# A change to a kernel

A Trainium2 kernel in Tile for eight cores. Each change is traced through the code before it is run; then its result is given, and at the end why.

## The inputs

From the reference program:

~~~python
D_MODEL = 1024
BATCH = 1
SEQ = 256
DEPTH = 1
N_META = 16
LEAD = 128
N_PAD = LEAD - N_META
M_HEADS = 4
M_HEAD_DIM = D_MODEL // M_HEADS
M_INNER = M_HEADS * M_HEAD_DIM
CONV_W = 4
CHUNK = 64
F_BIAS_LO = 3.0
F_BIAS_HI = 6.0
A_HEADS = 8
A_HEAD_DIM = D_MODEL // (2 * A_HEADS)
A_VDIM = 2 * A_HEAD_DIM
A_INNER = A_HEADS * A_VDIM
Q_BLOCK = 128
N_EXPERTS = 16
N_GROUPS = 4
EXPERTS_PER_GROUP = N_EXPERTS // N_GROUPS
TOP_K = 2
D_EXPERT = D_MODEL
DN_ALPHA = (2 * DEPTH) ** 0.25
DN_BETA = (8 * DEPTH) ** -0.25
LN_EPS = 1e-5
NEG = -1e30
SPLITS = (M_INNER, M_INNER, M_HEADS, M_HEADS, A_INNER, A_INNER, A_INNER, D_MODEL, D_MODEL)
D_IN = 7176
kernel_name = 'hybrid_mlstm_diffattn_groupmoe_block'
~~~

The reference program's inputs, by name, type and shape, before any split over the cores:

~~~text
x: bfloat16 [1, 256, 1024]
meta_tokens: bfloat16 [16, 1024]
ln_in_g: bfloat16 [1024]
ln_in_b: bfloat16 [1024]
w_in: bfloat16 [1, 1024, 7176]
conv_w: bfloat16 [1, 4, 1024]
conv_b: bfloat16 [1, 1024]
wq_m: bfloat16 [1, 4, 256, 256]
wk_m: bfloat16 [1, 4, 256, 256]
wv_m: bfloat16 [1, 4, 256, 256]
b_i: bfloat16 [1, 4]
b_f: bfloat16 [1, 4]
m_norm_g: bfloat16 [1, 1024]
lam_q1: bfloat16 [1, 64]
lam_k1: bfloat16 [1, 64]
lam_q2: bfloat16 [1, 64]
lam_k2: bfloat16 [1, 64]
a_norm_g: bfloat16 [1, 128]
w_branch_m: bfloat16 [1, 1024, 1024]
w_branch_a: bfloat16 [1, 1024, 1024]
w_out: bfloat16 [1, 1024, 1024]
ln1_g: bfloat16 [1, 1024]
ln1_b: bfloat16 [1, 1024]
ln2_g: bfloat16 [1, 1024]
ln2_b: bfloat16 [1, 1024]
w_router: bfloat16 [1024, 16]
router_bias: bfloat16 [16]
w_gate_e: bfloat16 [1, 16, 1024, 1024]
w_up_e: bfloat16 [1, 16, 1024, 1024]
w_down_e: bfloat16 [1, 16, 1024, 1024]
~~~

## The kernel

This version passes the check below. Parts that the changes do not touch are left out, as marked.

~~~python
# ... lines 1 to 5 stand in the diff
AF = mybir.ActivationFunctionType
OP = mybir.AluOpType
AX = mybir.AxisListType
CORES = ("core_a", "core_b", "hbm")
HEADS = ("core_a", "core_b")
G8 = [list(range(8))]
ALPHA = 2.0 ** 0.25
EPS = 1e-5
CAP = 64
LAM0 = 0.8 - 0.6
NEG = -1e30
DEPTH = 4
HOLD = {17: "ym", 22: "part", 27: "h1", 30: "cm"}
def input_shard_spec():
    return {
# ... lines 21 to 30 left out
        "w_out": (None, CORES, None),
        "w_gate_e": (None, CORES, None, None),
        "w_up_e": (None, CORES, None, None),
        "w_down_e": (None, CORES, None, None),
    }
def kernel(tc, ins, outs):
    nc = tc.nc
# ... lines 38 to 57 stand in the diff
        def tl(name, shape, dt=F, tag=None):
            return sb.tile([128, *shape], dt, name=name, tag=tag or name)
        def warm(n, width=128):
            wb = bank("wb")
            for _ in range(n):
                T.matmul(wb[:, :width], lhsT=ones16[:, :128], rhs=ones16[:, :width], start=True, stop=True)
        sync = mybir.DependencyInfo(mybir.DependencyClass.Sync, mybir.DependencyReason.DATA)
        def after(inst, dep):
            tc.add_manual_dep(inst.ins, dep.ins.name, sync, reason="load order")
        win = ins["w_in"][0]
        def wload(name, n, start):
            t = tl(name, [8, n], BF, tag=name)
            Y.dma_start(out=t[:], in_=win[:, bass.ds(start, n)].rearrange("(k p) n -> p k n", p=128))
            return t
        ones16 = tl("ones16", [272], H)
        V.memset(ones16[:], 1.0)
        prow = sb.tile([16, 128], BF, name="prow")
        prow2 = sb.tile([16, 128], BF, name="prow2")
        V.memset(prow2[:], 0.0)
        xt = tl("xt", [2, 1024], BF, tag="xt")
        x3 = ins["x"][0].rearrange("(t p) d -> p t d", p=128)
        Y.dma_start(out=xt[:, 0], in_=x3[:, 0])
# ... lines 80 to 104 stand in the diff
        Y.dma_start(out=w8[:], in_=win[:, 2048:2056].rearrange("(k p) n -> p k n", p=128))
        wva = tl("wva", [8, 130], BF)
        Y.dma_start(
            out=wva[:, :, 0:128],
            in_=win[:, bass.ds(pid * 128 + 4104, 128)].rearrange("(k p) n -> p k n", p=128),
        )
        wka = wload("wka", 128, pid * 128 + 3080)
        wqa = wload("wqa", 128, pid * 128 + 2056)
        def hload(name):
            t = tl(name, [2, 256], BF)
            Y.dma_start(out=t[:], in_=ins[name][0, 0].rearrange("(i p) e -> p i e", p=128))
            return t
        wk, wq, wv = hload("wk_m"), hload("wq_m"), hload("wv_m")
        wo = wload("wo", 256, head * 256 + 1024)
        wga = wload("wga", 128, pid * 128 + 5128)
        wgb = wload("wgb", 128, pid * 128 + 6152)
        wba = tl("wba", [8, 128], BF)
        Y.dma_start(out=wba[:], in_=ins["w_branch_a"][0].rearrange("(p k) n -> p k n", p=128))
        wbm = tl("wbm", [8, 128], BF)
        Y.dma_start(out=wbm[:].rearrange("p (m j) n -> p m (j n)", j=2), in_=ins["w_branch_m"][0].rearrange("(m p j) n -> p m (j n)", p=128, j=2))
        wout = tl("wout", [1024], BF)
        chunks = [Y.dma_start(out=wout[:], in_=ins["w_out"][0])]
        we = {nm: [tl(f"{nm}{e}", [8, 1024], BF) for e in range(2)] for nm in ("w_gate_e", "w_up_e", "w_down_e")}
        held = {}
        def chunk(out, in_):
            d = Y.dma_start(out=out, in_=in_)
            n = len(chunks)
            if n in HOLD:
                held[HOLD[n]] = d
            if len(chunks) >= DEPTH:
                after(d, chunks[-DEPTH])
            chunks.append(d)
        for e in range(2):
# ... lines 138 to 149 stand in the diff
        epst = tl("epst", [1])
        V.memset(epst[:], EPS)
        epsr = sb.tile([1, 130], F, name="epsr")
        V.memset(epsr[:, 0:128], 1.0)
        V.memset(epsr[:, 128:129], 0.0)
        V.memset(epsr[:, 129:130], EPS)
        mh = tl("mh", [4])
# ... lines 157 to 163 stand in the diff
        V.memset(nb2[:], 0.0)
        xm = tl("xm", [2, 275], H)
        V.memset(xm[:, :, 0:3], 0.0)
        vm = tl("vm", [3, 257], H)
        V.memset(vm[:, :, 256:257], 1.0)
        sel = tl("sel", [1024], BF)
        V.memset(sel[:], 0.0)
        def prsqrt(out, var, n, scale=1.0):
            ve = tl(out.tensor.name + "_ve", [4])
            V.tensor_scalar(ve[:, :n], var, scale, EPS, OP.mult, OP.add)
            P.tensor_tensor(out, ve[:, :n], mh[:, :n], OP.pow)
# ... lines 175 to 177 left out
        bif = tl("bif", [2], BF)
        cbrow = sb.tile([1, 256], BF, name="cbrow")
# ... lines 180 to 187 left out
        warm(44)
        for c in range(2):
            V.bn_stats(st[:, c], xt[:, 0, c * 512 : c * 512 + 512])
        V.bn_aggr(mv[:], st[:].rearrange("p c s -> p (c s)"))
        prsqrt(rs0[:], mv[:, 1:2], 1)
        P.dma_start(out=bif[:, 0:1], in_=ins["b_i"][:, :].to_broadcast([128, 1]))
        P.dma_start(out=bif[:, 1:2], in_=ins["b_f"][:, :].to_broadcast([128, 1]))
# ... lines 195 to 203 stand in the diff
        ms6, ms2 = tl("ms6", [6]), tl("ms2", [2])
        V.bn_stats(ms6[:], xme[:])
        V.bn_aggr(ms2[:], ms6[:])
        V.scalar_tensor_tensor(ms2[:, 1:2], ms2[:, 0:1], ms2[:, 0:1], ms2[:, 1:2], OP.mult, OP.add)
        pps = bank("pps", H)
        ppsb = pps[:].bitcast(BF)
        T.transpose(ppsb[:, :16], prow[:], idb[:16, :16])
        mp = bank("mp")
        T.matmul(mp[:, :2], lhsT=a48s[:, 128:256], rhs=ms2[:], start=True, stop=True)
        pcol = tl("pcol", [32])
        V.tensor_scalar(xn[:, 0], xt[:, 0], mv[:, 0:1], rs0[:], OP.subtract, OP.mult)
        V.tensor_copy(out=pcol[:, 0:16], in_=ppsb[:, :16])
        mm2, mvv = tl("mm2", [2]), tl("mvv", [1])
        V.tensor_copy(out=mm2[:], in_=mp[:, :2])
        V.scalar_tensor_tensor(mvv[:], mm2[:, 0:1], mm2[:, 0:1], mm2[:, 1:2], OP.mult, OP.subtract)
        tps = [bank(f"tp{k}", H) for k in range(4)]
        for k in range(8):
            T.transpose(tps[k // 2][:, (k % 2) * 256 : (k % 2) * 256 + 128], xn[:, 0, k * 128 : k * 128 + 128], id16)
        warm(12)
        T.transpose(ppsb[:, 16:32], prow2[:], idb[:16, :16])
        hT = tl("hT", [8, 272], H)
        def evac(eng, k, t):
            src = tps[k // 2][:, (k % 2) * 256 + t * 128 : (k % 2) * 256 + t * 128 + 128]
            dst = hT[:, k, 16 + t * 128 : 144 + t * 128]
            if eng is S:
                S.activation(dst, src, AF.Identity, bias=pcol[:, 8 + k : 9 + k], scale=pcol[:, k : k + 1])
            else:
                V.tensor_scalar(dst, src, pcol[:, k : k + 1], pcol[:, 8 + k : 9 + k], OP.mult, OP.add)
        m1x, nv1, rs1, mrs = tl("m1x", [2]), tl("nv1", [1]), tl("rs1", [1]), tl("mrs", [1])
        V.tensor_scalar(m1x[:], sx[:], 1.0 / 1024, None, OP.mult)
        V.scalar_tensor_tensor(nv1[:], m1x[:, 0:1], m1x[:, 0:1], m1x[:, 1:2], OP.mult, OP.subtract)
# ... lines 235 to 240 left out
        V.tensor_scalar(xn[:, 1], xt[:, 1], m1x[:, 0:1], rs1[:], OP.subtract, OP.mult)
        V.tensor_scalar(xnm[:], xme[:], mm2[:, 0:1], mrs[:], OP.subtract, OP.mult)
        for k in (5, 6, 7):
            evac(S, k, 0)
        V.tensor_copy(out=pcol[:, 16:32], in_=ppsb[:, 16:32])
        for k in (3, 4):
            evac(V, k, 0)
        for k in range(8):
# ... lines 249 to 255 stand in the diff
            evac(S, k, 1)
        mtv = mt[:, :128].rearrange("p (i k) -> p k i", k=8)
# ... lines 258 to 263 stand in the diff
            out=wva[:, :, 128:130],
            in_=w8[:].rearrange("p k (g h) -> p k g h", g=2)[:, :, :, bass.ds(head, 1)].rearrange("p k g h -> p k (g h)"),
        )
        P.tensor_copy(out=mgc[:], in_=mgb[:])
        hTo = tl("hTo", [8, 128], H)
        P.tensor_copy(out=hTo[:], in_=hT[:, :, bass.ds(half * 128 + 16, 128)])
        wr = tl("wr", [8, 16], BF)
# ... lines 271 to 288 stand in the diff
        for j in range(2):
            xp = bank("xp")
# ... lines 291 to 299 stand in the diff
            for k in range(8):
                T.matmul(vp[:n, :130], lhsT=hT[:, k, o : o + n], rhs=wva[:, k], start=k == 0, stop=k == 7)
            V.tensor_tensor(zt[:n, t], vp[:n, 128:130], bif[:n], OP.add)
            if t == 2:
                zabs, zmin = tl("zabs", [3]), tl("zmin", [3])
                V.scalar_tensor_tensor(zabs[:], zt[:, :, 1], -1.0, zt[:, :, 1], OP.mult, OP.min)
                V.tensor_scalar(zmin[:], zt[:, :, 1], 0.0, None, OP.min)
                ez, lz = tl("ez", [3]), tl("lz", [3])
                S.activation(ez[:], zabs[:], AF.Exp)
                S.activation(lz[:], ez[:], AF.Ln, bias=1.0)
            S.copy(out=va[:n, t], in_=vp[:n, :128])
        gates = tl("gates", [2, 3])
        V.tensor_copy(out=gates[:, 0], in_=zt[:, :, 0])
        V.tensor_tensor(gates[:, 1], lz[:], zmin[:], OP.subtract)
# ... lines 314 to 319 stand in the diff
            T.matmul(kap[:, :272], lhsT=wka[:, k], rhs=hT[:, k], start=k == 0, stop=k == 7)
        qaT = tl("qaT", [256], H)
        kaT = tl("kaT", [272], H)
        V.tensor_copy(out=kaT[:], in_=kap[:, :272])
        gbc = bank("gbc")
        gcol = bank("gcol")
        first = True
        for t, o, n in TOK:
            for z in range(2):
                T.matmul(
                    gbc[:, o:272], lhsT=ghl[:n, z, 1, t : t + 1].to_broadcast([n, 128]), rhs=tri[:n, 0 : 272 - o],
# ... lines 331 to 333 left out
                T.matmul(
                    gbc[:, o : o + n], lhsT=ghl[:n, z, 0, t : t + 1].to_broadcast([n, 128]), rhs=id16[:n, :n],
                    start=False, stop=t == 2 and z == 1, skip_group_check=True,
                )
        for t, o, n in TOK:
            for t2, o2, n2 in TOK[: t + 1]:
                lt = tri[:n2, 0:n] if t2 == t else tri[:n2, 128 : 128 + n]
                T.matmul(gcol[:n, 2 * t : 2 * t + 2], lhsT=lt, rhs=ghl[:n2, :, 1, t2], start=t2 == 0, stop=t2 == t)
        nbc = tl("nbc", [272])
        V.tensor_tensor_scan(nbc[:], gbc[:, :272], zer[:], 0.0, OP.max, OP.add)
        V.tensor_copy(out=nb2[:16, 0], in_=gcol[:16, 0:2])
        V.tensor_copy(out=nb2[:, 1:3].rearrange("p a b -> p (a b)"), in_=gcol[:, 2:6])
        nB = tl("nB", [3])
        V.tensor_tensor(nB[:], nb2[:, :, 0], nb2[:, :, 1], OP.add)
        Gc = tl("Gc", [3])
        V.tensor_tensor(Gc[:], nB[:], gates[:, 0], OP.add)
        nown = tl("nown", [128])
        V.tensor_copy(out=nown[:], in_=nbc[:, bass.ds(half * 128 + 16, 128)])
        earg = tl("earg", [2, 128])
        V.tensor_tensor(
            earg[:],
            m3[:, bass.ds(half * 128, 256)].rearrange("p (a b) -> p a b", a=2),
# ... lines 356 to 362 stand in the diff
        qap = bank("qap")
        for k in range(8):
            T.matmul(qap[:, :256], lhsT=wqa[:, k], rhs=hT[:, k, 16:272], start=k == 0, stop=k == 7)
        S.mul(qaT[:], qap[:, :256], 0.125)
        S.activation(ET[:16, 0], nown[:16], AF.Exp, bias=Gc[:16, 0:1], scale=-1.0)
# ... lines 368 to 374 stand in the diff
            cp = bank("cp")
            for tap in range(4):
                T.matmul(cp[:, :272], lhsT=dw[:, tap * 2 + j], rhs=xm[:, j, tap : tap + 272], start=tap == 0, stop=False)
            T.matmul(cp[:, :272], lhsT=cbrow[:, j * 128 : j * 128 + 128], rhs=ones16[0:1, :], start=False, stop=True)
            th = tl(f"th{j}", [272])
            S.activation(th[:], cp[:, :272], AF.Tanh, scale=0.5)
            cps.append((cp, th))
        def silu(j):
            cp, th = cps[j]
            V.scalar_tensor_tensor(xc[:, j], th[:], 1.0, cp[:, :272], OP.add, OP.mult)
        att, sss = [], []
        def scores(t):
            L = 144 + 128 * t
            nm, ax, sm = tl(f"nm{t}", [2]), tl(f"ax{t}", [2, 272], H), tl(f"sm{t}", [2])
            for z in range(2):
# ... lines 390 to 394 left out
                T.matmul(s_[:, L - 128 : L], lhsT=idb[:], rhs=maskd, start=False, stop=True, skip_group_check=True)
                V.tensor_reduce(nm[:, z : z + 1], s_[:, :L], AX.X, OP.max, negate=True)
                sss.append(s_)
            att.append((ax, sm, nm))
        def exps(t):
            L = 144 + 128 * t
            ax, sm, nm = att[t]
            for z in range(2):
                S.activation(ax[:, z, :L], sss[2 * t + z][:, :L], AF.Exp, bias=nm[:, z : z + 1], accum_out=sm[:, z : z + 1])
        conv(0)
        scores(0)
        exps(0)
# ... lines 407 to 415 stand in the diff
        kps = []
        for j in range(2):
            kp = bank("kp")
            for i in range(2):
                T.matmul(kp[:, :272], lhsT=wk[:, i, j * 128 : j * 128 + 128], rhs=xc[:, i], start=i == 0, stop=i == 1)
            kps.append(kp)
# ... lines 422 to 428 left out
        for k in range(8):
            T.matmul(op_[:, :256], lhsT=hTo[:, k], rhs=wo[:, k], start=k == 0, stop=k == 7)
        to = tl("to", [256])
        S.mul(kT[:, 0], kps[0][:, :272], 0.5 / 16)
        V.tensor_scalar(kT[:, 1], kps[1][:, :272], 0.5 / 16, None, OP.mult)
# ... lines 434 to 438 left out
        def diag(t):
# ... lines 440 to 442 left out
            V.tensor_scalar(dg[:, 0], id16, rc[:, 0:1], None, OP.mult)
            V.tensor_scalar(dg[:, 1], id16, rc[:, 1:2], nlam[:], OP.mult, OP.mult)
            dgs.append(dg)
        ats = []
        def weights_t(t):
            at = tl(f"at{t}", [3, 128], H)
            ap_, am_ = bank("ap"), bank("am")
            for kt, o, n in TOK[: t + 2]:
                for z in range(2):
                    dst = ap_[:, kt * 128 - 128 : kt * 128] if kt else am_[:16, :128]
                    T.matmul(
                        dst, lhsT=att[t][0][:, z, o : o + n], rhs=dgs[t][:, z],
# ... lines 455 to 457 left out
            S.copy(out=at[:, 1 : t + 2].rearrange("p a b -> p (a b)"), in_=ap_[:, : 128 * (t + 1)])
# ... lines 459 to 471 left out
        for t, o, n in TOK:
            for j in range(2):
                T.matmul(sp[:n, t * 128 : t * 128 + 128], lhsT=kT[:, j, o : o + n], rhs=qT[:, j], start=j == 0, stop=j == 1)
# ... lines 475 to 479 left out
        for t, o, n in TOK:
# ... lines 481 to 483 left out
            (V.tensor_copy if t == 1 else S.copy)(out=vm[:n, t, :256], in_=vp[:n, :256])
        weights_t(0)
        weights_t(1)
        V.tensor_tensor_reduce(junk[:], nown[:], id16, 1.0, 0.0, OP.mult, OP.add, ncol[:])
        V.tensor_copy(out=nBo[:], in_=nB[:, bass.ds(half + 1, 1)])
# ... lines 489 to 504 left out
        V.scalar_tensor_tensor(u[:], to[:], 1.0, np_[:, :256], OP.add, OP.mult)
        V.tensor_copy(out=dn[:], in_=np_[:, 256:257])
# ... lines 507 to 509 left out
        for t in range(2):
            V.tensor_scalar(dgo[:, t], id16, ops[t][:], 1.0 - LAM0, OP.mult, OP.mult)
# ... lines 512 to 515 left out
        V.tensor_scalar(yaT[:], ytp[:, :256], pcol[:, 26:27], None, OP.mult)
        V.bn_aggr(umv[:], ust[:])
        V.scalar_tensor_tensor(dn[:], dn[:], dn[:], umv[:, 1:2], OP.mult, OP.add)
        gate(wga)
        eaf = ea[:].rearrange("p k f -> p (k f)")
        inc = cc.remote_dma_broadcast_einops(
            eaf, yaT[:], remote_sem=cc.sems[0], repeat="R (i u) f -> S (R i) (u f)", sizes=dict(i=16, u=8)
# ... lines 523 to 529 stand in the diff
        tp = bank("ymp", H)
        for j in range(2):
            T.transpose(tp[:, j * 128 : j * 128 + 128], ym[:, j::2], id16)
        for j in range(2):
            ymt_op = V.tensor_scalar(
                ymT[:, j * 128 : j * 128 + 128], tp[:, j * 128 : j * 128 + 128], mgc[:, j : j + 1], None, OP.mult
            )
        after(held["ym"], ymt_op)
        inc = cc.remote_dma_broadcast_einops(em[:], ymT[:], remote_sem=cc.sems[1], repeat="R p f -> S p R f")
        cc.wait_inc(cc.sems[1], inc, acquire=[em[:]])
        cc1.__exit__(None, None, None)
        V.tensor_copy(out=sel[:, bass.ds(pid * 128, 128)], in_=idb[:])
        hc = tl("hc", [256], H)
        V.tensor_scalar(hc[:], hT[:, bass.ds(pid, 1), 16:272].rearrange("p a b -> p (a b)"), 2.0 * ALPHA, None, OP.mult)
        wps = []
        for t in range(2):
            for c in range(2):
                wp = bank("wp")
                T.matmul(wp[:], lhsT=hc[:, t * 128 : t * 128 + 128], rhs=sel[:, c * 512 : c * 512 + 512], start=True, stop=False)
                wps.append(wp)
# ... lines 550 to 552 left out
        m2 = tl("m2", [256])
        V.scalar_tensor_tensor(m2[:], tg[:, 1], 1.0, pa[:, :256], OP.add, OP.mult)
        pm = bank("pm")
        for k in range(8):
            m, j = k // 2, k % 2
            T.matmul(
                pm[:, :256].rearrange("p (a b) -> p a b", a=2), lhsT=wbm[:, k],
                rhs=em[:, 2 * m : 2 * m + 2, j * 128 : j * 128 + 128], start=k == 0, stop=k == 7,
            )
# ... lines 562 to 569 stand in the diff
        for ts in tss:
# ... lines 571 to 597 stand in the diff
        def ln4(r, g, b, nm, outs_):
            q = bank(nm + "q")
            T.matmul(q[:, :2], lhsT=epsr[:, 0:128], rhs=epsr[:, 128:130], start=True, stop=False)
            s6, m2_ = tl(nm + "s6", [6]), tl(nm + "m2", [2])
            V.bn_stats(s6[:], r)
            V.bn_aggr(m2_[:], s6[:])
# ... lines 604 to 623 stand in the diff
        cc.wait_inc(cc.sems[0], inc, acquire=[tok[:].rearrange("p t d -> p (t d)")])
        warm(8, 256)
        h1T = tl("h1T", [2, 128], H)
        hp = bank("h1p", H)
        for f in range(2):
            T.transpose(hp[:, f * 128 : f * 128 + 128], h1h[:, f::2], id16)
        V.tensor_copy(out=h1T[:].rearrange("p a b -> p (a b)"), in_=hp[:, :256])
# ... lines 631 to 638 stand in the diff
        V.tensor_reduce(mx[:], lgp, AX.X, OP.max, negate=True)
        ex, sme = small("ex", 16), small("sme", 1)
        S.activation(ex[:], lgp, AF.Exp, bias=mx[:], accum_out=sme[:])
        rse = small("rse", 1)
        V.reciprocal(rse[:], sme[:])
        rsel = small("rsel", 16)
        V.scalar_tensor_tensor(rsel[:], ex[:], rse[:], rb[:], OP.mult, OP.add)
# ... lines 646 to 648 left out
        V.tensor_scalar(ing[:], gs[:], top[:, 0:1], NEG, OP.is_lt, OP.mult)
        V.tensor_tensor(
            rsel[:].rearrange("p (g e) -> p g e", e=4), rsel[:].rearrange("p (g e) -> p g e", e=4),
            ing[:].unsqueeze(2).to_broadcast([32, 4, 4]), OP.add,
# ... lines 653 to 655 left out
        V.scalar_tensor_tensor(wt[:], rsel[:], top2[:, 1:2], ex[:], OP.is_ge, OP.mult)
        V.tensor_reduce(ws[:], wt[:], AX.X, OP.add)
        V.reciprocal(ws[:], ws[:])
        after(held["cm"], V.tensor_scalar(cm[:], wt[:], ws[:], None, OP.mult))
        inc = cc.remote_dma_broadcast_einops(
            comb[:], cm[:], remote_sem=cc.sems[1], repeat="R (t i) d -> S (R i) t d", sizes=dict(t=2, i=16)
        )
        cc.wait_inc(cc.sems[1], inc, acquire=[comb[:]])
# ... lines 664 to 666 left out
        V.tensor_scalar(mk[:], comb[:, :, bass.ds(pid * 2, 2)], 0.0, None, OP.is_gt)
        cown = tl("cown", [2, 2])
        V.tensor_copy(out=cown[:], in_=comb[:, :, bass.ds(pid * 2, 2)])
        pp = bank("pp")
        T.matmul(pp[:, 0:2], lhsT=tri[:, :128], rhs=mk[:, 0], start=True, stop=True)
        T.matmul(pp[:, 2:4], lhsT=ones16[:, :128], rhs=mk[:, 0], start=True, stop=False)
# ... lines 673 to 678 stand in the diff
        pw = tl("pw", [2, 2, CAP], H)
        for t in range(2):
            for e in range(2):
                V.tensor_scalar(oh[:, t, e], iota1[:], pos[:, 2 * t + e : 2 * t + e + 1], None, OP.is_equal)
        for t in range(2):
            for e in range(2):
                P.tensor_scalar(pw[:, t, e], oh[:, t, e], cown[:, t, e : e + 1], None, OP.mult)
        xg = tl("xg", [8, 128], H, tag="wga")
        def gather(xg, oh):
            for g in range(4):
# ... lines 689 to 693 left out
                            xp[:, k2 * 128 : k2 * 128 + 128], lhsT=tok[:, t, k * 128 : k * 128 + 128],
                            rhs=oh[:, t].rearrange("p a b -> p (a b)"), start=t == 0, stop=t == 1,
                        )
                (V.tensor_copy if g % 2 else S.copy)(
                    out=xg[:, g * 2 : g * 2 + 2].rearrange("p a b -> p (a b)"), in_=xp[:, :256]
                )
# ... lines 700 to 710 stand in the diff
            tp = bank("pwp", H)
            for t in range(2):
                T.transpose(tp[:, t * 128 : t * 128 + 128], pw[:, t].rearrange("p a b -> p (a b)"), id16)
            V.tensor_copy(out=pwT[:], in_=tp[:, :256])
        def gate_up(hx, xg, e, mid=None):
            gp, up = bank("gp_"), bank("up_")
            for pt, nm in ((gp, "w_gate_e"), (up, "w_up_e")):
                for k in range(8):
                    for j in range(8):
                        T.matmul(
                            pt[:, j * CAP : j * CAP + CAP], lhsT=we[nm][e][:, k, j * 128 : j * 128 + 128],
                            rhs=xg[:, k, e * CAP : e * CAP + CAP],
                            start=k == 0 and j == 0, stop=k == 7 and j == 7, skip_group_check=True,
                        )
            if mid:
                mid()
            sg = tl(f"sg{e}", [512], F, tag="sg")
            S.activation(sg[:], gp[:], AF.Silu)
            hf = hx[:, e].rearrange("p a b -> p (a b)")
            for z in range(2):
                V.tensor_tensor(
                    hf[:, z * 256 : z * 256 + 256], sg[:, z * 256 : z * 256 + 256], up[:, z * 256 : z * 256 + 256], OP.mult
                )
        gate_up(hx, xg, 0, lambda: transpose_pw(pwT, pw))
        gate_up(hx, xg, 1)
        ovf = tl("ovf", [2, 1024], H, tag="wxm")
# ... lines 737 to 743 stand in the diff
                for t in range(2):
                    for e in range(2):
# ... lines 746 to 753 stand in the diff
                        for e in range(2):
                            T.matmul(
# ... lines 756 to 765 stand in the diff
        ye = tl("ye", [1024], H, tag="wgb")
        part2 = tl("part2", [2, 1024], H, tag="part")
# ... lines 768 to 820 stand in the diff
~~~

## The check

Each version is built for the chip and then run in the instruction-level simulator with its race detector on. The run must end, and the outputs must be finite and agree with the reference within bounds. A version can fail by a data race, a semaphore race, a deadlock, NaN or inf, wrong values, a read of memory that it has not written, or a refusal by the build. The simulator fills memory that was never written with NaN and refuses most reads of bytes that still belong to an earlier tile. Tile gives a tile its slot at its first write; tiles of one tag take their slots in the order in which the code first writes them, while other ready work may be reordered; a deadlock over slots is found when the kernel is built. The race detector takes semaphore waits and drains, with what follows from them, as order. Queue order serves between TensorE's matmuls and transposes, except in the row-tile case below; on another engine it does not order a compute instruction's write after an earlier compute instruction's read, whatever the distance. It also counts as data races, when nothing orders them, two engines on one PSUM bank and 32-partition quadrant, reads included; two matmuls from different row tiles of one tiling mode into one bank and quadrant; and two Pool instructions in which different Q7 cores both read or both write the same 16 partitions, the cores being counted from each operand's start partition. A wait on an engine's compute instruction covers its earlier compute instructions. Most reads of SBUF or PSUM bytes last written under another tensor's name are refused, padding included.

## Change 1, to the kernel above

~~~diff
--- before.py
+++ after.py
@@ -1,5 +1,3 @@
-import ml_dtypes
-import numpy as np
 import concourse.bass as bass
 from concourse import mybir
 BF, H, F = mybir.dt.bfloat16, mybir.dt.float16, mybir.dt.float32
@@ -38,20 +36,6 @@
     pid = nc.partition_id()
     V, S, T, P, Y = nc.vector, nc.scalar, nc.tensor, nc.gpsimd, nc.sync
     TOK = ((0, 0, 16), (1, 16, 128), (2, 144, 128))
-    idx = np.arange(128)
-    i128 = np.eye(128, dtype=np.float32)
-    le = (idx[:, None] <= idx[None, :]).astype(np.float32)
-    blk = lambda n: ((idx[:, None] // n) == (idx[None, :] // n)).astype(np.float32)
-    own = (idx % 64) // 2
-    mean = (own[:, None] == own[None, :]) / 4.0
-    bf = lambda a: a.astype(np.float32).astype(ml_dtypes.bfloat16).view(np.float16)
-    mask = np.where(idx[:, None] < idx[None, :], NEG, 0.0)
-    tabd = nc.inline_tensor(
-        np.concatenate(
-            [i128.astype(np.float16), bf(mean), bf(blk(8) / 8.0), bf(mask), bf(mask.T), le.astype(np.float16)], 1
-        ),
-        "consttab",
-    )
     with tc.sbuf_pool(name="sb", bufs=1) as sb, tc.psum_pool(name="ps", bufs=8) as ps, tc.manual_schedule():
         def bank(name, dt=F):
             return ps.tile([128, 512] if dt == F else [128, 1024], dt, name=name, tag="bank")
@@ -80,25 +64,37 @@
         Y.dma_start(out=xt[:, 1], in_=x3[:, 1])
         xme = tl("xme", [128], BF)
         S.dma_start(out=xme[:], in_=ins["meta_tokens"].rearrange("i (k d) -> (i k) d", k=8))
-        tab = tl("tab", [912], H)
-        S.dma_start(out=tab[:, 0:768], in_=tabd[:, :])
-        id16, tri = tab[:, 0:128], tab[:, 640:912]
-        V.memset(tab[:, 768:912], 1.0)
-        maskd = tab[:, 384:512].bitcast(BF)
+        I32 = mybir.dt.int32
+        iof, io8, io32 = tl("iof", [128], H), tl("io8", [128], H), tl("io32", [128], H)
+        pin, pii, pcl = tl("pin", [1], I32), tl("pii", [2], I32), tl("pcl", [3])
+        kw = dict(allow_small_or_imprecise_dtypes=True)
+        P.iota(pin[:], [[0, 1]], base=0, channel_multiplier=1)
+        P.iota(iof[:], [[1, 128]], base=0, channel_multiplier=0, **kw)
+        P.iota(io8[:], [[1, 16], [0, 8]], base=0, channel_multiplier=0, **kw)
+        P.iota(io32[:], [[0, 4], [1, 32]], base=0, channel_multiplier=0, **kw)
+        io4 = sb.tile([4, 128], H, name="io4")
+        P.iota(io4[:], [[1, 4], [0, 32]], base=0, channel_multiplier=0, **kw)
+        V.tensor_scalar(pii[:, 0:1], pin[:], 3, None, OP.logical_shift_right)
+        V.tensor_scalar(pii[:, 1:2], pin[:], 31, None, OP.bitwise_and)
+        V.tensor_copy(out=pcl[:, 0:1], in_=pin[:])
+        V.tensor_copy(out=pcl[:, 1:3], in_=pii[:])
+        id16t, tri = tl("id16", [128], H), tl("tri", [272], H)
+        id16 = id16t[:]
+        V.tensor_scalar(id16, iof[:], pcl[:, 0:1], None, OP.is_equal)
         a48s = tl("a48s", [256])
+        V.tensor_scalar(a48s[:, 128:256], io8[:], pcl[:, 1:2], 0.125, OP.is_equal, OP.mult)
         idb = tl("idb", [128], BF)
+        V.tensor_copy(out=idb[:], in_=id16)
         m3 = tl("m3", [384], BF)
-        V.memset(m3[:, 0:128], NEG)
-        V.memset(m3[:, 256:384], 0.0)
+        maskt = tl("maskt", [128], BF)
+        maskd = maskt[:]
         iota1 = tl("iota1", [CAP], H)
+        sel4 = sb.tile([4, 128], BF, name="sel4")
         S.dma_start(out=prow[0:8], in_=ins["ln_in_g"][:].rearrange("(k p) -> k p", p=128))
         S.dma_start(out=prow[8:16], in_=ins["ln_in_b"][:].rearrange("(k p) -> k p", p=128))
         S.preload_act_table_set("natural_log_exp_and_others")
         P.dma_start(out=prow2[0:8], in_=ins["conv_w"][0].rearrange("t (j p) -> (t j) p", p=128))
         P.dma_start(out=prow2[10:11], in_=ins["a_norm_g"][:, :])
-        P.tensor_copy(out=a48s[:], in_=tab[:, 128:384].bitcast(BF))
-        P.tensor_copy(out=idb[:], in_=id16)
-        P.tensor_copy(out=m3[:, 128:256], in_=tab[:, 512:640].bitcast(BF))
         head, half = pid // 2, pid % 2
         wxm = wload("wxm", 256, head * 256)
         w8 = tl("w8", [8, 8], BF)
@@ -138,12 +134,13 @@
             for nm in ("w_gate_e", "w_up_e"):
                 for k in range(8):
                     chunk(we[nm][e][:, k], ins[nm][0, e, k * 128 : k * 128 + 128])
-        for c in range(2):
-            for k in range(0, 8, 2):
+        for c0, n in ((0, 512), (512, 256), (768, 256)):
+            ks = 1024 // n
+            for k in range(0, 8, ks):
                 for e in range(2):
                     chunk(
-                        we["w_down_e"][e][:, k : k + 2, c * 512 : c * 512 + 512],
-                        ins["w_down_e"][0, e, k * 128 : k * 128 + 256, c * 512 : c * 512 + 512].rearrange(
+                        we["w_down_e"][e][:, k : k + ks, c0 : c0 + n],
+                        ins["w_down_e"][0, e, k * 128 : (k + ks) * 128, c0 : c0 + n].rearrange(
                             "(k p) n -> p k n", p=128
                         ),
                     )
@@ -157,7 +154,6 @@
         V.memset(mh[:], -0.5)
         zer = tl("zer", [272])
         V.memset(zer[:], 0.0)
-        V.tensor_tensor_scan(iota1[:], ones16[:, :CAP], zer[:, :CAP], 0.0, OP.add, OP.add)
         zt = tl("zt", [3, 2])
         V.memset(zt[:], 0.0)
         nb2 = tl("nb2", [3, 2])
@@ -195,9 +191,9 @@
         P.dma_start(out=cbrow[:], in_=ins["conv_b"][:, :])
         mgb, mgc = tl("mgb", [2], BF), tl("mgc", [2])
         P.dma_start(out=mgb[:], in_=ins["m_norm_g"][0].rearrange("(p j) -> p j", j=2))
-        lamt = tl("lamt", [4, 64], BF)
+        lamt = sb.tile([1, 4, 64], BF, name="lamt")
         for n, nm in enumerate(["lam_q1", "lam_k1", "lam_q2", "lam_k2"]):
-            P.dma_start(out=lamt[:, n], in_=ins[nm][:, :].to_broadcast([128, 64]))
+            P.dma_start(out=lamt[:, n], in_=ins[nm][:, :])
         sx = tl("sx", [2])
         S.activation(xn[:, 1], xt[:, 1], AF.Identity, accum_out=sx[:, 0:1])
         S.activation(xn[:, 1], xt[:, 1], AF.Square, accum_out=sx[:, 1:2])
@@ -249,7 +245,7 @@
             T.transpose(tps[k // 2][:, (k % 2) * 256 + 128 : (k % 2) * 256 + 256], xn[:, 1, k * 128 : k * 128 + 128], id16)
         mt = bank("mt", H)
         T.transpose(mt[:, :128], xnm[:], id16)
-        warm(20)
+        warm(12)
         for k in (0, 1, 2, 3, 4):
             evac(V, k, 1)
         for k in (5, 6, 7):
@@ -258,6 +254,15 @@
         hm = tl("hm", [8, 16])
         V.tensor_tensor(hm[:], mtv, pcol[:, 0:8].unsqueeze(2).to_broadcast([128, 8, 16]), OP.mult)
         V.tensor_tensor(hT[:, :, 0:16], hm[:], pcol[:, 8:16].unsqueeze(2).to_broadcast([128, 8, 16]), OP.add)
+        V.tensor_scalar(tri[:, 0:128], iof[:], pcl[:, 0:1], None, OP.is_ge)
+        V.memset(tri[:, 128:272], 1.0)
+        V.tensor_scalar(maskd, iof[:], pcl[:, 0:1], NEG, OP.is_gt, OP.mult)
+        V.memset(m3[:, 0:128], NEG)
+        V.tensor_scalar(m3[:, 128:256], iof[:], pcl[:, 0:1], NEG, OP.is_lt, OP.mult)
+        V.memset(m3[:, 256:384], 0.0)
+        V.tensor_scalar(a48s[:, 0:128], io32[:], pcl[:, 2:3], 0.25, OP.is_equal, OP.mult)
+        V.tensor_scalar(sel4[:], io4[:], pcl[:4, 0:1], None, OP.is_equal)
+        V.tensor_scalar(iota1[:], iof[:, :CAP], 1.0, None, OP.add)
         cc1 = tc.collective(replica_groups=G8, shared_outs=[ea[:].rearrange("p k f -> p (k f)"), em[:]], sems=2)
         cc = cc1.__enter__()
         V.tensor_copy(
@@ -271,18 +276,12 @@
         P.dma_start(out=wr[:].rearrange("p (k j) n -> p k (j n)", j=2), in_=ins["w_router"][:, :].rearrange("(k p j) n -> p k (j n)", p=128, j=2))
         rb = sb.tile([32, 16], BF, name="rb")
         P.dma_start(out=rb[:], in_=ins["router_bias"][:].unsqueeze(0).to_broadcast([32, 16]))
-        def rowq(name):
-            t = tl(name + "_q", [256], BF)
-            src = ins[name]
+        lnrow = sb.tile([4, 4, 256], BF, name="lnrow")
+        for n, nm in enumerate(["ln1_g", "ln1_b", "ln2_g", "ln2_b"]):
+            src = ins[nm]
             src = src[:] if len(src.shape) == 1 else src[0]
-            for c in range(2):
-                P.dma_start(
-                    out=t[c * 64 : c * 64 + 64],
-                    in_=src[c * 512 : c * 512 + 512].rearrange("(q f) -> q f", q=2).unsqueeze(0).to_broadcast([32, 2, 256]),
-                )
-            return t
-        l1g, l1b = rowq("ln1_g"), rowq("ln1_b")
-        l2g, l2b = rowq("ln2_g"), rowq("ln2_b")
+            P.dma_start(out=lnrow[:, n], in_=src.rearrange("(q f) -> q f", q=4))
+        lnp = tl("lnp", [4, 256], BF, tag="wo")
         s4a = tl("s4a", [8, 256], H, tag="xt")
         tok = tl("tok", [2, 1024], H, tag="xn")
         xps = []
@@ -291,9 +290,6 @@
             for k in range(8):
                 T.matmul(xp[:, :272], lhsT=wxm[:, k, j * 128 : j * 128 + 128], rhs=hT[:, k], start=k == 0, stop=k == 7)
             (V.tensor_copy if j else S.copy)(out=xm[:, j, 3:275], in_=xp[:, :272])
-        dw = tl("dw", [8, 128], BF)
-        for n in range(8):
-            V.tensor_scalar(dw[:, n], idb[:], pcol[:, 16 + n : 17 + n], None, OP.mult)
         va = tl("va", [3, 128], H)
         for t, o, n in TOK:
             vp = bank("vp")
@@ -314,6 +310,9 @@
         ghl = tl("ghl", [2, 2, 3], H)
         V.tensor_copy(out=ghl[:, 0], in_=gates[:])
         V.tensor_tensor(ghl[:, 1], gates[:], ghl[:, 0], OP.subtract)
+        dw = tl("dw", [8, 128], BF)
+        for n in range(8):
+            V.tensor_scalar(dw[:, n], idb[:], pcol[:, 16 + n : 17 + n], None, OP.mult)
         S.preload_act_table_set("exp_and_others")
         kap = bank("kap")
         for k in range(8):
@@ -356,7 +355,8 @@
             nown[:].unsqueeze(1).to_broadcast([128, 2, 128]),
             OP.subtract,
         )
-        lp, lsum, lex, nlam = tl("lp", [2, 64]), tl("lsum", [2]), tl("lex", [2]), tl("nlam", [1])
+        lp, lsum = sb.tile([1, 2, 64], F, name="lp"), sb.tile([1, 2], F, name="lsum")
+        lex, nl1, nlam = sb.tile([1, 2], F, name="lex"), sb.tile([1, 1], F, name="nl1"), tl("nlam", [1])
         for z in range(2):
             V.tensor_tensor_reduce(lp[:, z], lamt[:, 2 * z], lamt[:, 2 * z + 1], 1.0, 0.0, OP.mult, OP.add, lsum[:, z : z + 1])
         ET = tl("ET", [3, 128])
@@ -368,7 +368,7 @@
         S.activation(ET[:, 1], earg[:, 1], AF.Exp, bias=Gc[:, 1:2])
         S.activation(ET[:, 2], earg[:, 0], AF.Exp, bias=Gc[:, 2:3])
         S.activation(lex[:], lsum[:], AF.Exp)
-        V.scalar_tensor_tensor(nlam[:], lex[:, 1:2], -LAM0, lex[:, 0:1], OP.add, OP.subtract)
+        V.scalar_tensor_tensor(nl1[:], lex[:, 1:2], -LAM0, lex[:, 0:1], OP.add, OP.subtract)
         xc = tl("xc", [2, 272], H)
         cps = []
         def conv(j):
@@ -407,9 +407,12 @@
         silu(0)
         conv(1)
         silu(1)
+        nlp = bank("nlp")
+        T.matmul(nlp[:, 0:1], lhsT=epsr[:, 0:128], rhs=nl1[:], start=True, stop=True)
         xco = tl("xco", [2, 128], H)
         V.tensor_copy(out=xco[:], in_=xc[:, :, bass.ds(half * 128 + 16, 128)])
         scores(1)
+        V.tensor_copy(out=nlam[:], in_=nlp[:, 0:1])
         kT = tl("kT", [2, 272], H)
         qT = tl("qT", [2, 128], H)
         qp = bank("qp")
@@ -523,7 +526,13 @@
         )
         cc.wait_inc(cc.sems[0], inc, acquire=[eaf])
         P.tensor_tensor(urs[:], dn[:], mh[:, 0:1], OP.pow)
-        warm(6, 256)
+        warm(2, 256)
+        for n in range(2):
+            lnb = bank("lnb")
+            T.matmul(
+                lnb[:], lhsT=sel4[:], rhs=lnrow[:, 2 * n : 2 * n + 2].rearrange("p a b -> p (a b)"), start=True, stop=True
+            )
+            S.copy(out=lnp[:, 2 * n : 2 * n + 2].rearrange("p a b -> p (a b)"), in_=lnb[:])
         ym = tl("ym", [256], H)
         V.tensor_scalar(ym[:], u[:], umv[:, 0:1], urs[:], OP.subtract, OP.mult)
         ymT = tl("ymT", [256], H)
@@ -562,8 +571,6 @@
         m1 = tl("m1", [256])
         mg = tl("mg", [256], H)
         part = tl("part", [2, 1024], H, tag="part")
-        A2 = "R (S i) (q f) -> S (i q) R f"
-        AZ = dict(S=8, i=16, q=2)
         cc2 = tc.collective(replica_groups=G8, shared_outs=[s4a[:]], sems=1)
         cc = cc2.__enter__()
         tss = [slice(0, 128), slice(128, 256)]
@@ -571,27 +578,26 @@
             V.scalar_tensor_tensor(m1[:, ts], tg[:, 0, ts], 1.0, pm[:, ts], OP.add, OP.mult)
         for ts in tss:
             V.tensor_tensor(mg[:, ts], m1[:, ts], m2[:, ts], OP.add)
-        for t, ts in enumerate(tss):
-            for c in range(2):
+        for c in range(2):
+            for t, ts in enumerate(tss):
                 wp = wps[t * 2 + c]
                 T.matmul(wp[:], lhsT=mg[:, ts], rhs=wout[:, c * 512 : c * 512 + 512], start=False, stop=True)
-                if c:
+                if t:
                     part_op = S.mul(part[:, t, c * 512 : c * 512 + 512], wp[:], 0.5)
                 else:
                     V.tensor_scalar(part[:, t, c * 512 : c * 512 + 512], wp[:], 0.5, None, OP.mult)
         after(held["part"], part_op)
-        def a2a(dst, src, n, sem):
-            t, c = n % 2, n // 2
+        def a2a(dst, src, q, sem):
             return cc.remote_dma_broadcast_einops(
-                dst[n * 32 : n * 32 + 32], src[:, t, c * 512 : c * 512 + 512], remote_sem=sem, rearrange=A2, sizes=AZ
+                dst[q * 32 : q * 32 + 32], src[:, :, q * 256 : q * 256 + 256], remote_sem=sem,
+                rearrange="R (S i) t f -> S (t i) R f", sizes=dict(S=8, i=16),
             )
-        def agt(dst, src, n, sem):
-            t, c = n % 2, n // 2
+        def agt(dst, src, q, sem):
             return cc.remote_dma_broadcast_einops(
-                dst[:, t, c * 512 : c * 512 + 512], src[n * 32 : n * 32 + 32], remote_sem=sem,
-                repeat="R (i q) f -> S (R i) (q f)", sizes=dict(i=16, q=2),
+                dst[:, :, q * 256 : q * 256 + 256], src[q * 32 : q * 32 + 32], remote_sem=sem,
+                repeat="R (t i) f -> S (R i) t f", sizes=dict(i=16, t=2),
             )
-        inc = sum(a2a(s4a, part, n, cc.sems[0]) for n in (0, 2, 1, 3))
+        inc = sum(a2a(s4a, part, n, cc.sems[0]) for n in range(4))
         cc.wait_inc(cc.sems[0], inc, acquire=[s4a[:]])
         cc2.__exit__(None, None, None)
         warm(16, 256)
@@ -604,20 +610,19 @@
             V.scalar_tensor_tensor(m2_[:, 1:2], m2_[:, 0:1], m2_[:, 0:1], m2_[:, 1:2], OP.mult, OP.add)
             warm(4, 256)
             T.matmul(q[:, :2], lhsT=a48s[:, 0:128], rhs=m2_[:], start=False, stop=True)
-            m4, ve, r4 = tl(nm + "m4", [2]), tl(nm + "ve", [1]), tl(nm + "r4", [1])
-            V.tensor_copy(out=m4[:], in_=q[:, :2])
-            V.scalar_tensor_tensor(ve[:], m4[:, 0:1], m4[:, 0:1], m4[:, 1:2], OP.mult, OP.subtract, reverse1=True)
+            ve, r4 = tl(nm + "ve", [1]), tl(nm + "r4", [1])
+            V.scalar_tensor_tensor(ve[:], q[:, 0:1], q[:, 0:1], q[:, 1:2], OP.mult, OP.subtract, reverse1=True)
             P.tensor_tensor(r4[:], ve[:], mh[:, 0:1], OP.pow)
             y = tl(nm + "y", [256])
-            V.scalar_tensor_tensor(y[:], r, m4[:, 0:1], g[:], OP.subtract, OP.mult)
+            V.scalar_tensor_tensor(y[:], r, q[:, 0:1], g, OP.subtract, OP.mult)
             for o in outs_:
-                last = V.scalar_tensor_tensor(o, y[:], r4[:], b[:], OP.mult, OP.add)
+                last = V.scalar_tensor_tensor(o, y[:], r4[:], b, OP.mult, OP.add)
             return last
         sa = bank("sa")
         for r in range(8):
             T.matmul(sa[:, :256], lhsT=id16, rhs=s4a[:, r], start=r == 0, stop=r == 7)
         h1h = tl("h1h", [256], H)
-        after(held["h1"], ln4(sa[:, :256], l1g, l1b, "l1", [h1h[:]]))
+        after(held["h1"], ln4(sa[:, :256], lnp[:, 0], lnp[:, 1], "l1", [h1h[:]]))
         cc3 = tc.collective(replica_groups=G8, shared_outs=[tok[:].rearrange("p t d -> p (t d)"), comb[:]], sems=2)
         cc = cc3.__enter__()
         inc = sum(agt(tok, h1h, n, cc.sems[0]) for n in range(4))
@@ -631,8 +636,8 @@
         lgb = bank("lgp")
         lgp = lgb[:32, :16]
         for k in range(8):
-            T.matmul(lgp, lhsT=h1T[:, k % 2, (k // 4) * 64 + (k // 2) % 2 : (k // 4) * 64 + 64 : 2], rhs=wr[:, k], start=k == 0, stop=k == 7)
-        warm(16, 256)
+            T.matmul(lgp, lhsT=h1T[:, k % 2, (k // 2) * 32 : (k // 2) * 32 + 32], rhs=wr[:, k], start=k == 0, stop=k == 7)
+        warm(30, 256)
         def small(nm, *shape):
             return sb.tile([32, *shape], F, name=nm)
         mx = small("mx", 1)
@@ -673,6 +678,7 @@
         T.matmul(pp[:, 2:4], lhsT=tri[:, :128], rhs=mk[:, 1], start=False, stop=True)
         T.matmul(pp[:, 4:6], lhsT=ones16[:, :128], rhs=mk[:, 0], start=True, stop=False)
         T.matmul(pp[:, 4:6], lhsT=ones16[:, :128], rhs=mk[:, 1], start=False, stop=True)
+        warm(5, 256)
         pos = tl("pos", [4])
         V.tensor_tensor(pos[:], pp[:, :4], mk[:].rearrange("p t e -> p (t e)"), OP.mult)
         oh = tl("oh", [2, 2, CAP], H)
@@ -700,11 +706,8 @@
         gather(xg, oh)
         cnt = sb.tile([1, 1], mybir.dt.int32, name="cnt")
         V.tensor_reduce(cnt[:], pp[0:1, 4:6], AX.X, OP.max)
-        ET_ = mybir.EngineType
-        many = nc.values_load(
-            cnt[:], engines=[ET_.PE, ET_.Activation, ET_.DVE], min_val=0, max_val=256,
-            skip_runtime_bounds_check_because="a count of the 256 tokens",
-        )
+        ah1 = tl("ah1", [256], H)
+        V.tensor_scalar(ah1[:], h1h[:], ALPHA, None, OP.mult)
         hx = tl("hx", [2, 8, CAP], H, tag="wqa")
         pwT = tl("pwT", [256], H)
         def transpose_pw(pwT, pw):
@@ -737,7 +740,8 @@
         P.memset(ovf[:].rearrange("p t d -> p (t d)"), 0.0)
         pos2, oh2, pw2 = tl("pos2", [4]), tl("oh2", [2, 2, CAP], H, tag="wk_m"), tl("pw2", [2, 2, CAP], H, tag="wq_m")
         xg2, hx2, pwT2 = tl("xg2", [8, 128], H, tag="wka"), tl("hx2", [2, 8, CAP], H, tag="wva"), tl("pwT2", [256], H, tag="wv_m")
-        ye2 = tl("ye2", [512], H, tag="kT")
+        hrow = tl("hrow", [512], H, tag="kT")
+        sg2 = tl("sg2", [512], F, tag="sg")
         def more(n):
             with tc.If(many > n * CAP):
                 V.tensor_scalar(pos2[:], pos[:], float(-n * CAP), None, OP.add)
@@ -746,8 +750,26 @@
                         V.tensor_scalar(oh2[:, t, e], iota1[:], pos2[:, 2 * t + e : 2 * t + e + 1], None, OP.is_equal)
                         V.tensor_scalar(pw2[:, t, e], oh2[:, t, e], cown[:, t, e : e + 1], None, OP.mult)
                 gather(xg2, oh2)
-                gate_up(hx2, xg2, 0, lambda: transpose_pw(pwT2, pw2))
-                gate_up(hx2, xg2, 1)
+                transpose_pw(pwT2, pw2)
+                for f in range(2):
+                    fs = slice(f * 512, f * 512 + 512)
+                    pg, pu = bank("pg"), bank("pu")
+                    for pt, nm in ((pg, "w_gate_e"), (pu, "w_up_e")):
+                        for k in range(8):
+                            for e in range(2):
+                                T.matmul(
+                                    pt[e * CAP : e * CAP + CAP, :], lhsT=xg2[:, k, e * CAP : e * CAP + CAP],
+                                    rhs=we[nm][e][:, k, fs], start=k == 0, stop=k == 7,
+                                )
+                    S.activation(sg2[:], pg[:], AF.Silu)
+                    V.tensor_tensor(hrow[:], sg2[:], pu[:], OP.mult)
+                    tp = bank("hxp", H)
+                    for j in range(4):
+                        T.transpose(tp[:, j * 128 : j * 128 + 128], hrow[:, j * 128 : j * 128 + 128], id16)
+                    V.tensor_copy(
+                        out=hx2[:, :, f * 4 : f * 4 + 4],
+                        in_=tp[:, :512].rearrange("p (j e s) -> p e j s", j=4, e=2),
+                    )
                 for c in range(2):
                     yp2 = bank("yp2")
                     for j in range(8):
@@ -756,10 +778,10 @@
                                 yp2[e * CAP : e * CAP + CAP, :], lhsT=hx2[:, e, j],
                                 rhs=we["w_down_e"][e][:, j, c * 512 : c * 512 + 512], start=j == 0, stop=j == 7,
                             )
-                    S.copy(out=ye2[:], in_=yp2[:])
+                    S.copy(out=hrow[:], in_=yp2[:])
                     for t in range(2):
                         wp = bank("wp3")
-                        T.matmul(wp[:], lhsT=pwT2[:, t * 128 : t * 128 + 128], rhs=ye2[:], start=True, stop=True)
+                        T.matmul(wp[:], lhsT=pwT2[:, t * 128 : t * 128 + 128], rhs=hrow[:], start=True, stop=True)
                         V.tensor_tensor(ovf[:, t, c * 512 : c * 512 + 512], ovf[:, t, c * 512 : c * 512 + 512], wp[:], OP.add)
                 if n < 256 // CAP - 1:
                     more(n + 1)
@@ -768,53 +790,61 @@
         s4b = tl("s4b", [8, 256], H, tag="ea")
         cc4 = tc.collective(replica_groups=G8, shared_outs=[s4b[:]], sems=1)
         cc = cc4.__enter__()
-        yps = [bank("yp"), bank("yp")]
-        def down(c, js):
+        pieces = [slice(0, 512), slice(512, 768), slice(768, 1024)]
+        yps = [bank("yp") for _ in pieces]
+        def down(c, js, es=(0, 1)):
+            n = pieces[c].stop - pieces[c].start
             for j in js:
-                for e in range(2):
+                for e in es:
                     T.matmul(
-                        yps[c][e * CAP : e * CAP + CAP, :], lhsT=hx[:, e, j],
-                        rhs=we["w_down_e"][e][:, j, c * 512 : c * 512 + 512], start=j == 0, stop=j == 7,
+                        yps[c][e * CAP : e * CAP + CAP, :n], lhsT=hx[:, e, j],
+                        rhs=we["w_down_e"][e][:, j, pieces[c]], start=j == 0, stop=j == 7,
                     )
-                if c == 1 and j % 2:
-                    warm(2, 256)
-            if 7 in js:
-                S.copy(out=ye[:, c * 512 : c * 512 + 512], in_=yps[c][:])
+            if 7 in js and 1 in es:
+                S.copy(out=ye[:, pieces[c]], in_=yps[c][:, :n])
         def scatter(c):
+            cs, n = pieces[c], pieces[c].stop - pieces[c].start
+            wp = [bank("wp2"), bank("wp2")]
+            T.matmul(wp[1][:, :n], lhsT=id16, rhs=ovf[:, 1, cs], start=True, stop=False)
             for t in range(2):
-                wp = bank("wp2")
-                cs = slice(c * 512, c * 512 + 512)
-                if t:
-                    T.matmul(wp[:], lhsT=id16, rhs=ovf[:, t, cs], start=True, stop=False)
-                T.matmul(wp[:], lhsT=pwT[:, t * 128 : t * 128 + 128], rhs=ye[:, cs], start=t == 0, stop=True)
-                if t:
-                    S.copy(out=part2[:, t, cs], in_=wp[:])
-                else:
-                    V.tensor_tensor(part2[:, t, cs], wp[:], ovf[:, t, cs], OP.add)
-        down(0, range(8))
+                T.matmul(wp[t][:, :n], lhsT=pwT[:, t * 128 : t * 128 + 128], rhs=ye[:, cs], start=t == 0, stop=True)
+            V.tensor_tensor(part2[:, 0, cs], wp[0][:, :n], ovf[:, 0, cs], OP.add)
+            S.copy(out=part2[:, 1, cs], in_=wp[1][:, :n])
+        down(0, range(8), (0,))
+        ET_ = mybir.EngineType
+        many = nc.values_load(
+            cnt[:], engines=[ET_.PE, ET_.Activation, ET_.DVE], min_val=0, max_val=256,
+            skip_runtime_bounds_check_because="a count of the 256 tokens",
+        )
+        down(0, range(8), (1,))
         more(1)
         down(1, range(4))
         scatter(0)
+        warm(2, 256)
         down(1, range(4, 8))
+        warm(2, 256)
+        down(2, range(4))
         scatter(1)
-        inc = sum(a2a(s4b, part2, n, cc.sems[0]) for n in range(4))
+        warm(2, 256)
+        sb2 = bank("sb2")
+        T.matmul(sb2[:, :256], lhsT=id16, rhs=ah1[:], start=True, stop=False)
+        down(2, range(4, 8))
+        scatter(2)
+        inc = sum(a2a(s4b, part2, q, cc.sems[0]) for q in range(4))
         cc.wait_inc(cc.sems[0], inc, acquire=[s4b[:]])
         cc4.__exit__(None, None, None)
-        ah1 = tl("ah1", [256], H)
-        V.tensor_scalar(ah1[:], h1h[:], ALPHA, None, OP.mult)
-        sb2 = bank("sb2")
-        T.matmul(sb2[:, :256], lhsT=id16, rhs=ah1[:], start=True, stop=False)
+        warm(14, 256)
         for r in range(8):
             T.matmul(sb2[:, :256], lhsT=id16, rhs=s4b[:, r], start=False, stop=r == 7)
         fo = tl("fo", [256], BF)
-        ln4(sb2[:, :256], l2g, l2b, "l2", [fo[:]])
+        ln4(sb2[:, :256], lnp[:, 2], lnp[:, 3], "l2", [fo[:]])
         res = tl("res", [2, 1024], BF, tag="em")
         cc5 = tc.collective(replica_groups=G8, shared_outs=[res[:].rearrange("p t d -> p (t d)")], sems=2)
         cc = cc5.__enter__()
-        for t in range(2):
-            inc = sum(agt(res, fo, n, cc.sems[t]) for n in (t, 2 + t))
-            cc.wait_inc(cc.sems[t], inc, acquire=[res[:, t]])
+        for c in range(2):
+            inc = sum(agt(res, fo, q, cc.sems[c]) for q in (2 * c, 2 * c + 1))
+            cc.wait_inc(cc.sems[c], inc, acquire=[res[:, :, c * 512 : c * 512 + 512]])
         cc5.__exit__(None, None, None)
         ov = outs[0][0].rearrange("(t p) d -> p t d", p=128)
-        Y.dma_start(out=ov[:, 0], in_=res[:, 0])
-        S.dma_start(out=ov[:, 1], in_=res[:, 1])
+        for c, eng in ((0, Y), (1, S)):
+            eng.dma_start(out=ov[:, :, c * 512 : c * 512 + 512], in_=res[:, :, c * 512 : c * 512 + 512])
~~~

### Trace

1. The hunks in order:
- Imports and the inline table go. `iof`, `io8`, `io32`, `io4`, `pin`, `pii`, `pcl` build `id16`, `a48s`, `idb`, and later `tri`, `maskd`, `m3`, `sel4`, `iota1`.
- `w_down_e` loads become columns 0-511, 512-767, 768-1023.
- `lamt`, `lp`, `lsum`, `lex` shrink to one partition; `nl1` and bank `nlp` spread lambda to `nlam`.
- `warm` counts change; `dw` moves after `ghl`.
- `lnrow` [4,4,256], bank `lnb` and `lnp` (tag `wo`) replace `rowq`.
- `a2a`/`agt` take a feature quarter `q`; router columns follow.
- `ln4` drops the `m4` copy and reads `q` in PSUM.
- `more` uses `pg`, `pu`, `hrow`, `hxp`; `values_load` moves.
- `down`/`scatter` take three pieces; `ah1` and `sb2` move; outputs split by column half.

2. Constants. `pin` is p, `pii` is p>>3 and p&31, and `pcl` holds the three as fp32. `io8` at column 17 is 2, and partition 17>>3 is 2, so the 8-block matrix gets 0.125 there. `io32` at column 33 is 1 and matches p = 1, 33, 65, 97: four entries of 0.25. `tri` holds 1 where column >= p, as `le` did. `maskd` is NEG where column > p, and the middle of `m3` where column < p, its transpose. `iota1` is column + 1, equal to the old scan of ones. Values to 127 are exact in fp16. The bitwise ops act on int32. These writes precede the readers in code, and Tile supplies the waits.

3. Are early readers served? `idb` and `a48s[:, 128:256]` are written before the `pps` and `mp` work. `tri` and `maskd` are written after `hT`, ahead of `gbc`, `gcol` and `scores`. `dw` is filled before `conv(0)`. Whether a left-out line names `tab` or `np` cannot be seen.

4. Lambda. `nl1` is [1,1] on partition 0. `lhsT=epsr[:, 0:128]` is a row of ones, so `nlp[:, 0:1]` has `nl1` on 128 partitions. The copy to `nlam` stands before the printed definition of `diag`. All operands are fp32, and no row is unwritten.

5. LN rows. `lnrow[q, n]` holds features q*256..q*256+255 of tensor n. `io4` gives m//32, so `sel4[k, m]` is 1 where k = m//32, and partition 70 receives row 2. A bank takes 512 fp32, exactly 2 KiB. `lnp` is 4*256*4 = 4096 bytes and `wo` is 8*256*2 = 4096 bytes. `wo` is last read by the `op_` matmuls, before the `lnp` copies, so the slot can be released.

6. Exchange layout. Source partition is (S,i), with t and 256 features; the destination is `q*32 + t*16 + i`, at slot R. For q=0, rows 0-31; q=3, rows 96-127, features 768-1023. `a48s[:, 0:128]` averages rows p, p±32..., which are the four quarters of one token. `agt` inverts to partition R*16+i, t, q*256. The router with k=0 reads columns 0-31, even features; k=5 reads columns 64-95, odd features of quarter 2; `wr[:, 5]` is feature 512 + 2p + 1. k=7 reads columns 96-127. These agree, and all 32 router rows stay in (t i) order, as `cm` expects.

7. Weight loads. For n=256, ks=4, so k=0 and 4 cover all eight rows of blocks; for n=512, ks=2. Every column is written. The chunk numbers used by `HOLD` (17 to 30) lie among the first 33 chunks, `wout` plus 32 gate/up, which do not move.

8. Expert overflow. `pg[e*64 : e*64+64]` uses column tiles in separate quadrants, so `start` for e=1 does not clear e=0. `hrow` has rows (e,s); transposing block j gives tp[f, (e s)], and the copy places it at `hx2[:, e, f*4+j, s]`. f=0 fills j 0-3, f=1 fills 4-7. `pwT2` is filled by `transpose_pw` before the `wp3` matmul. `hrow` is 1024 bytes in the `kT` slot of 1088; `sg2` follows `sg1` under one tag. Reuse of `hrow` for the down result comes after its transposes, with Tile ordering the write.

9. Banks. `yps[0]` is copied to `ye` when 7 is in js and 1 in es, thus before `more(1)`. At `scatter(0)`, `yps[1]` is open with two `wp` banks; later `yps[2]`, two `wp`, a `wb` and `sb2`. At most about six are open of eight, and none waits on a reader behind it. `scatter` writes `wp[1]` first, closed by the t=1 matmul; V reads one bank and S the other. `ah1` is written before `sb2` starts.

10. `ln4`: `V.scalar_tensor_tensor(ve[:], q[:, 0:1], q[:, 0:1], q[:, 1:2], ...)`. The middle operand is a pointer scalar, but in0 and in1 are both PSUM tensors. The Trainium skill's PSUM page says a VectorE instruction may take one PSUM tensor input, and that a second reads as zeros with no error reported. Does this fail the check? On silicon `ve` would be 0 - m*m, negative, and its power -0.5 would be NaN. The page names no refusal by the compiler back end, and the printed account of the simulator does not list this behaviour. The line stays a real hazard; whether the check models it is open. The following `y` has one PSUM tensor (`r`), a PSUM pointer scalar and an SBUF `g`, which is allowed.

11. Outputs. c=0 waits `cc.sems[0]` for q 0 and 1, c=1 `cc.sems[1]` for 2 and 3; each acquires its 512 columns, and each output DMA reads one such half. One semaphore per half leaves no shared count.

12. Weighing. Layouts, slots, banks and semaphores close. The riskiest new access is `ve` in `ln4`; no printed line closes it, yet the documented effect is silent on the chip and no refusal is stated. The forecast leans to a pass, with NaN or a refusal from that line as the main alternative.

Verdict before the run: it passes the check (chance of passing: 57 in 100).

### Result

The version was refused by the build.

~~~text
ValueError: I-919: both tensor inputs of this Vector instruction are in PSUM, and the engine takes the second as zeros. Copy one of them to SBUF first
I-919 was traced at kernel.py:675
~~~

## Trying a fix

Step 10 found it: I-919 means `q[:, 0:1]` and `q[:, 1:2]` in the `ve` line. The diff counts that line 614, so `kernel.py:675` follows another numbering. One tensor input must be in SBUF; copying only the second keeps the direct `q` reads. No other printed Vector line repeats it.

~~~diff
--- before.py
+++ after.py
@@ -612,5 +612,7 @@
             T.matmul(q[:, :2], lhsT=a48s[:, 0:128], rhs=m2_[:], start=False, stop=True)
             ve, r4 = tl(nm + "ve", [1]), tl(nm + "r4", [1])
-            V.scalar_tensor_tensor(ve[:], q[:, 0:1], q[:, 0:1], q[:, 1:2], OP.mult, OP.subtract, reverse1=True)
+            e2 = tl(nm + "e2", [1])
+            V.tensor_copy(out=e2[:], in_=q[:, 1:2])
+            V.scalar_tensor_tensor(ve[:], q[:, 0:1], q[:, 0:1], e2[:], OP.mult, OP.subtract, reverse1=True)
             P.tensor_tensor(r4[:], ve[:], mh[:, 0:1], OP.pow)
             y = tl(nm + "y", [256])
~~~

`ve` now has one PSUM tensor, a PSUM pointer scalar and an SBUF tensor, the same mix of memories as `y`, and its value is unchanged. The two `e2` tiles take no more per partition than the removed `m4` tiles held. The remaining risk is a fault that the refusal hid, in the bank lifetimes, the new overflow path or the quartered exchange; the trace found those sound. Chance of passing: 77 in 100.

The patched version passed the check.

The run confirms that, with `q[:, 1:2]` copied into `e2`, the build accepts `ve` and nothing hidden behind the refusal fails the check; the patched version was not run on a chip. The patch cures the fault: the second tensor input now comes from SBUF. It gives up a small part of the change, since one `q` column is copied again. The printed code shows no other place to mend.

## Why change 1 failed

A Vector instruction may take at most one tensor input from PSUM; pointer scalars do not count, nor do the inputs of the `MATCH_VALUE_LOAD` + `FIND_INDEX_8` and `MATCH_VALUE_LOAD` + `MATCH_REPLACE_8` pairs. The rule stands in the build's message and in the Trainium skill's PSUM page. Before the change the copy `V.tensor_copy(out=m4[:], in_=q[:, :2])` protected these lines, because `ve` then read both of its tensor inputs from SBUF.

On a chip. The build refuses this version, so no program exists and nothing reaches a chip.

The trace in hindsight. Step 10 found the exact line and the exact rule, then closed on the absence of a stated refusal: "The page names no refusal by the compiler back end". Step 12 carried this into the forecast: "no refusal is stated. The forecast leans to a pass". What was assumed without checking is that a documented operand rule, with "no printed line" to close the breach, might go unenforced. The check as described includes refusal by the build and wrong values, so a refusal and zeros read in place of `q[:, 1:2]` were both failures; neither leads to a pass. The diff itself showed the protection being removed: it deletes the `m4` copy and puts `q` in all three operand places.

A smaller slip is in step 5: "`lnp` is 4*256*4 = 4096 bytes" is wrong, since `lnp = tl("lnp", [4, 256], BF, tag="wo")` is bf16 and takes 4*256*2 = 2048 bytes a partition. It still fits the `wo` slot of 4096, and the patched version, which keeps it, passed.

To carry over. When a change drops a PSUM-to-SBUF copy and feeds the bank straight to a Vector instruction, count its tensor inputs in PSUM, leaving out pointer scalars and the inputs of the two `MATCH_VALUE_LOAD` pairs; two break the rule, and that counts as a failure even where no refusal is documented.
